# A change to a kernel

A Trainium2 kernel in raw Bass. Each change is traced through the code before it is run; then its result is given, and at the end why.

## The inputs

From the reference program:

~~~python
D_MODEL = 1024
BATCH = 1
SEQ = 256
DEPTH = 2
GLA_HEADS = 4
GLA_DK = 64
GLA_DV = 128
GLA_KEY = GLA_HEADS * GLA_DK
GLA_VAL = GLA_HEADS * GLA_DV
GATE_RANK = 16
GATE_NORMALIZER = 16.0
CHUNK = 64
CONV_CH = 512
CONV_WIDTH = 31
MIX_WIDTH = GLA_VAL + CONV_CH
IN_COLS = 2 * GLA_KEY + 2 * GLA_VAL + GATE_RANK + 2 * CONV_CH
D_FF = 2816
N_EXPERTS = 8
TOP_K = 2
N_DENSE = (DEPTH + 1) // 2
N_MOE = DEPTH // 2
EPS = 1e-6
kernel_name = "hybrid_gla_conformer_moe_trunk"
_drawn_inputs = setup_inputs
def setup_inputs(seed: int = 0) -> dict:
    key = jax.random.key(seed)
    ks = jax.random.split(key, 24)
    f32 = jnp.float32
    nrm = lambda k, s, sc: jax.random.normal(k, s, f32) * sc
    D = D_MODEL
    return {
        "x": jax.random.normal(ks[0], (BATCH, SEQ, D), f32),
        "ln1_w": 1.0 + nrm(ks[1], (DEPTH, D), 0.02),
        "w_in": nrm(ks[2], (DEPTH, D, IN_COLS), D ** -0.5),
        "w_gate_up": nrm(ks[3], (DEPTH, GATE_RANK, GLA_KEY), GATE_RANK ** -0.5),
        "b_gate": nrm(ks[4], (DEPTH, GLA_KEY), 0.1),
        "gla_norm_w": 1.0 + nrm(ks[5], (DEPTH, GLA_DV), 0.02),
        "conv_w": nrm(ks[6], (DEPTH, CONV_WIDTH, CONV_CH), CONV_WIDTH ** -0.5),
        "conv_b": nrm(ks[7], (DEPTH, CONV_CH), 0.02),
        "cn_w": 1.0 + nrm(ks[8], (DEPTH, CONV_CH), 0.02),
        "cn_b": nrm(ks[9], (DEPTH, CONV_CH), 0.02),
        "w_out": nrm(ks[10], (DEPTH, MIX_WIDTH, D), MIX_WIDTH ** -0.5),
        "ln2_w": 1.0 + nrm(ks[11], (DEPTH, D), 0.02),
        "wd_gate": nrm(ks[12], (N_DENSE, D, D_FF), D ** -0.5),
        "wd_up": nrm(ks[13], (N_DENSE, D, D_FF), D ** -0.5),
        "wd_down": nrm(ks[14], (N_DENSE, D_FF, D), D_FF ** -0.5),
        "w_router": nrm(ks[15], (N_MOE, D, N_EXPERTS), D ** -0.5),
        "we_gate": nrm(ks[16], (N_MOE, N_EXPERTS, D, D_FF), D ** -0.5),
        "we_up": nrm(ks[17], (N_MOE, N_EXPERTS, D, D_FF), D ** -0.5),
        "we_down": nrm(ks[18], (N_MOE, N_EXPERTS, D_FF, D), D_FF ** -0.5),
        "final_norm_w": 1.0 + nrm(ks[19], (D,), 0.02),
    }
def setup_inputs(seed=0):
    import zlib
    import numpy as np
    out = dict(_drawn_inputs(seed))
    spreads = {}
    factors = {}
    for name, (base, spread) in spreads.items():
        noise = np.random.default_rng([zlib.crc32(name.encode()), seed]).standard_normal(out[name].shape)
        drawn = base * np.exp(spread * noise) if base else spread * noise
        out[name] = __import__('jax').numpy.asarray(drawn.astype(out[name].dtype))
    for name, factor in factors.items():
        out[name] = (out[name] * factor).astype(out[name].dtype)
    return out
~~~

## The kernel

This version passes the check below. Parts that the changes do not touch are left out, as marked.

~~~python
from contextlib import ExitStack
import concourse.bass as bass
from concourse import mybir
F32 = mybir.dt.float32
F32R = mybir.dt.float32r
I32 = mybir.dt.int32
U8 = mybir.dt.uint8
ALU = mybir.AluOpType
ACT = mybir.ActivationFunctionType
AX = mybir.AxisListType.X
P = 128
UNIT = 2048
RAW = 11
# ... lines 14 to 17 left out
def trunk(nc, x, ln1_w, w_in, w_gate_up, b_gate, gla_norm_w, conv_w, conv_b, cn_w, cn_b, w_out,
          ln2_w, wd_gate, wd_up, wd_down, w_router, we_gate, we_up, we_down, final_norm_w, out):
    _, T, D = x.shape
    L, _, IN_COLS = w_in.shape
    RANK, KEY = w_gate_up.shape[1:]
    DV = gla_norm_w.shape[1]
# ... lines 24 to 27 left out
    FF = wd_gate.shape[2]
    NE = w_router.shape[2]
    TT, KD, CT, KT = T // P, D // P, CH // P, KEY // P
    HALF = D // 2
    assert (T, D, DK, DV, KEY, L) == (256, 1024, 64, P, 256, 2) and FF % 512 == 256 and NE == 8
# ... lines 33 to 41 left out
    N_MIX = N_IN + N_OUT
    CHUNKS = FF // 256
    N_FF = 3 * CHUNKS
    BASE = [0, N_MIX + N_FF]
    DENSE0 = N_MIX
    MOE0 = BASE[1] + N_MIX
    def number_of(l, name):
        return BASE[l] + ORDER[l].index(name)
    def used(n):
        for l in range(L):
            if BASE[l] <= n < BASE[l] + N_IN:
                return BASE[l] + DONE[l].index(ORDER[l][n - BASE[l]]) + 1
        return n + 1
    assert N_FF % RAW == 0 and N_FF % MOE_RING == 0
    EC = FF // 512 + 1
    plan = []
    for c in range(EC):
        parts = 2 if c < EC - 1 else 1
        plan += [("gate", c, p) for p in range(parts)] + [("up", c, p) for p in range(parts)]
        if c:
            plan += [("down", c - 1, 0), ("down", c - 1, 1)]
# ... lines 63 to 71 stand in the diff
    EXTRA = (2 * T) // (P + 1)
    ITEMS = NE + EXTRA
    DIAGS = 6
    ctx = ExitStack()
    with ctx:
        def sem(name):
            return ctx.enter_context(nc.semaphore(name))
        def on(stack):
            return lambda name, shape, dt=F32: stack.enter_context(nc.sbuf_tensor(name, shape, dt))
        sb = on(ctx)
        s_raw = ExitStack()
        raw = [on(s_raw)(f"raw{i}", [P, UNIT]) for i in range(RAW)]
# ... lines 84 to 86 left out
        X = sb("X", [P, TT, D])
# ... lines 88 to 159 left out
        eg = se("eg", [P, 512])
        eact = se("eact", [P, 512])
# ... lines 162 to 165 left out
        cur = se("cur", [P, TT])
        mark = se("mark", [P, TT, 3])
        slot_gate = se("slot_gate", [P, 1])
        picked = se("picked", [P, 3])
        rows_at = se("rows_at", [P, 1], I32)
        token_row = se("token_row", [P, T])
        started = se("started", [P, 3])
        rout = se("rout", [P, 24, TT, NE])
        before = se("before", [P, P])
        slot_no = se("slot_no", [P, P])
        s4.close()
# ... lines 177 to 182 stand in the diff
        rows_ready, lnw_ready = sem("rows_ready"), sem("lnw_ready")
        gr_ready, small_ready = sem("gr_ready"), sem("small_ready")
        hi_ready, lo_ready, unit_used = sem("hi_ready"), sem("lo_ready"), sem("unit_used")
        first_half_hi, first_half_lo = sem("first_half_hi"), sem("first_half_lo")
        pool_step, consts_ready, turned_rows, params_ready = sem("pool_step"), sem("consts_ready"), sem("turned_rows"), sem("params_ready")
        small_hi, small_lo, router_ready = sem("small_hi"), sem("small_lo"), sem("router_ready")
        squared, rooted, inverted, normed = sem("squared"), sem("rooted"), sem("inverted"), sem("normed")
        h_turned, t_hi_ready, t_lo_ready = sem("h_turned"), sem("t_hi_ready"), sem("t_lo_ready")
        tile_done = sem("tile_done")
        added = sem("added")
        half_done, half_added, x_turned, xT_ready = sem("half_done"), sem("half_added"), sem("x_turned"), sem("xT_ready")
        gr_done, gr_copied, logit_done = (sem(s) for s in ("gr_done", "gr_copied", "logit_done"))
        cgate_ready, cu_ready, pads_ready = (sem(s) for s in ("cgate_ready", "cu_ready", "pads_ready"))
        diag_ready, diag_used = sem("diag_ready"), sem("diag_used")
        conv_step = [sem(f"conv_step{c}") for c in range(CT)]
        gate_abs, gate_exp, gate_ln, gate_min, gate_sub, cum_ready = (sem(s) for s in ("gate_abs", "gate_exp", "gate_ln", "gate_min", "gate_sub", "cum_ready"))
        qk_ready, v_ready = sem("qk_ready"), sem("v_ready")
        dif_ready, decay_ready, qkE_ready, level_done, level_read = (sem(s) for s in (
            "dif_ready", "decay_ready", "qkE_ready", "level_done", "level_read"))
        coarse_read = sem("coarse_read")
        o_done, o_squared, o_summed, o_rooted, o_inverted, og_ready, o_gated, o_turned, mix_hi, mix_lo = (sem(s) for s in (
            "o_done", "o_squared", "o_summed", "o_rooted", "o_inverted", "og_ready", "o_gated", "o_turned", "mix_hi", "mix_lo"))
        c_summed, c_centred, c_squared, c_varied, c_rooted, c_inverted, c_scaled, c_silu, c_hi, c_lo = (sem(s) for s in (
            "c_summed", "c_centred", "c_squared", "c_varied", "c_rooted", "c_inverted", "c_scaled", "c_silu", "c_hi", "c_lo"))
        dgate_ready, dact_ready, dT_hi_ready, dT_lo_ready = (sem(s) for s in ("dgate_ready", "dact_ready", "dT_hi_ready", "dT_lo_ready"))
        counts_done, xs_half_ready, xs_lo_half_ready = sem("counts_done"), sem("xs_half_ready"), sem("xs_lo_half_ready")
        y_half_done, end_hi, end_lo, end_scaled, end_root = (sem(s) for s in ("y_half_done", "end_hi", "end_lo", "end_scaled", "end_root"))
        d_turned = sem("d_turned")
        logits_done, route_step, lead_exp, choice_ready, places_done, meta_ready, lead_ready = (sem(s) for s in (
            "logits_done", "route_step", "lead_exp", "choice_ready", "places_done", "meta_ready", "lead_ready"))
        cur_ready, sel_ready, gathered, xs_hi_ready, xs_lo_ready = (sem(s) for s in (
            "cur_ready", "sel_ready", "gathered", "xs_hi_ready", "xs_lo_ready"))
        picked_ready = sem("picked_ready")
        egate_ready, eact_ready, eT_done, eT_hi_ready, eT_lo_ready = (sem(s) for s in (
            "egate_ready", "eact_ready", "eT_done", "eT_hi_ready", "eT_lo_ready"))
        y_hi_ready, y_lo_ready, scattered, quad_added, selT_done, selT_ready = (sem(s) for s in (
            "y_hi_ready", "y_lo_ready", "scattered", "quad_added", "selT_done", "selT_ready"))
        out_stored = sem("out_stored")
        h_stored, rows_ready_at, xg_ready, xg_turned = sem("h_stored"), sem("rows_ready_at"), sem("xg_ready"), sem("xg_turned")
        rows_taken = sem("rows_taken")
# ... lines 223 to 226 left out
        zeros_stored, y_stored, y_loaded, y_summed, dest_ready = (sem(s) for s in (
# ... lines 228 to 243 left out
        def in_bank(name):
            return YB[:, 2 + "QK".index(name), :] if name in "QK" else WB[IN_BANK[name]]
        def turn_bank(j, q):
            return WB[TURN_BANKS[j][q]]
# ... lines 248 to 251 left out
        def hi_slot(n):
            return (n - MOE0) % (RING if n < MOE0 else MOE_RING)
        def hi_before(n):
            return n - (RING if n < MOE0 + MOE_RING else MOE_RING)
        wg_v = we_gate[0].rearrange("e (k p) f -> e p k f", p=P)
        wu_v = we_up[0].rearrange("e (k p) f -> e p k f", p=P)
        wd_v = we_down[0].rearrange("e (k p) n -> e p k n", p=P)
        @block.sync
        def _(sp):
            def small(l):
                sp.dma_start(tap_rows[0:TAPS * CT, l, :], conv_w[l].rearrange("w (c p) -> (w c) p", p=P)).then_inc(rows_ready, 16)
                for src, at0, k in ((b_gate, PV_BG, KT), (conv_b, PV_CB, CT), (cn_w, PV_CW, CT), (cn_b, PV_CBB, CT), (gla_norm_w, PV_GN, 1)):
                    r = l * NPV + at0
                    sp.dma_start(pv_rows[r:r + k, :], src[l].rearrange("(c p) -> c p", p=P)).then_inc(rows_ready, 16)
            for t in range(TT):
                sp.dma_start(X[:, t, :], x[0, P * t:P * (t + 1), :]).then_inc(x_ready[t], 16)
            def load(n, src, k):
                slot, _ = slot_use(n)
                if n >= RAW:
                    sp.wait_ge(unit_used, used(n - RAW))
                sp.dma_start(raw[slot][:].rearrange("p (k c) -> p k c", k=k), src).then_inc(raw_ready[slot], 16)
            def load_mixer(l):
                for j, name in enumerate(ORDER[l]):
                    c0 = IN_AT[name]
                    load(BASE[l] + j, w_in[l, :, c0:c0 + 256].rearrange("(k p) c -> p k c", p=P), 8)
                    if l == 0 and j == 0:
                        for layer in range(L):
                            sp.dma_start(gr_raw[:, layer], w_in[layer, :, OFF_R:OFF_R + RANK].rearrange("(k p) c -> p k c", p=P)).then_inc(gr_ready, 16)
                    if l == 0 and j == 1:
                        for layer in range(L):
                            small(layer)
                        sp.dma_start(pv_rows[L * NPV:L * NPV + KD, :], ln2_w[1].rearrange("(k p) -> k p", p=P)).then_inc(rows_ready, 16)
                        sp.dma_start(wgu[:], w_gate_up.rearrange("l r c -> r l c")).then_inc(small_ready, 16)
                        sp.dma_start(rt_raw[:], w_router[0].rearrange("(k p) e -> p k e", p=P)).then_inc(small_ready, 16)
# ... lines 286 to 293 left out
                    n += 2
                if c:
                    load(n, wd_down[0, 256 * (c - 1):256 * c, :].rearrange("(k p) n -> p k n", p=P), 2)
                    n += 1
            load_mixer(1)
            def load_expert(e, item):
                for u, (what, c, part) in enumerate(plan):
                    slot, _ = slot_use(MOE0 + u)
                    sp.wait_ge(unit_used, item * N_FF + (MOE0 + u - RAW + 1))
                    if what == "down":
                        k0 = 4 * c + 2 * part
# ... lines 305 to 314 stand in the diff
                load_expert(e, e)
            sp.wait_ge(meta_ready, 1)
            last = sp.value_load(meta[0:1, 0:1], min_val=NE - 1, max_val=ITEMS - 1)
            with sp.If(last > NE - 1):
                with sp.Fori(NE - 1, last) as k:
                    e = sp.value_load(meta[0:1, bass.ds(k - (NE - 2), 1)], min_val=0, max_val=NE - 1)
                    load_expert(e, k + 1)
            for t in range(TT):
                sp.wait_ge(normed, 4 * TT + [1, 3][t])
                sp.dma_start(out[0, P * t:P * (t + 1), :], h[:, t, :]).then_inc(out_stored, 16)
            sp.wait_ge(out_stored, 16 * TT)
# ... lines 326 to 410 left out
            last = pool.value_load(meta[0:1, 0:1], min_val=NE - 1, max_val=ITEMS - 1)
            with pool.If(last > NE - 1):
                with pool.Fori(NE - 1, last) as k:
                    fetch_rows(k + 1)
        @block.scalar
        def _(act):
            def hi(n, item=None):
                slot, use = slot_use(n)
                if item is None:
                    act.wait_ge(raw_ready[slot], 16 * use)
                    if hi_before(n) >= 0:
# ... lines 422 to 427 stand in the diff
            def preload(func):
                act.activation(idle[:, len(preloads):len(preloads) + 1], eps[:], func)
                preloads.append(func)
            def square(j, t, unread=None):
                act.activation(h[:, t, :] if unread is None else unread, X[:, t, :], ACT.Square, accum_out=ss[:, t:t + 1]).then_inc(squared, 1)
                act.wait_ge(squared, TT * j + t + 1)
                act.activation(rstd[:, t:t + 1], ss[:, t:t + 1], ACT.Sqrt, scale=1.0 / D, bias=eps[:]).then_inc(rooted, 1)
            def turned(j, t):
                for g in range(2):
                    q = 2 * t + g
                    act.wait_ge(h_turned, 4 * j + q + 1)
# ... lines 439 to 448 left out
            def mixer(l):
# ... lines 450 to 462 left out
                def coarse(n):
# ... lines 464 to 467 left out
                    for r in range(2):
                        bank = YB[:, 2 * (n % 2) + r, :]
                        if n == 0:
                            act.activation(attx[:, r].rearrange("p a i -> p (a i)"), bank[:, 0:2 * P], ACT.Copy).then_inc(coarse_read, 1)
                            continue
                        for p0 in range(0, P, 2 * s):
                            act.activation(att[p0:p0 + s, r, :, p0 + s:p0 + 2 * s],
                                           bank.rearrange("p (a i) -> p a i", i=P)[p0:p0 + s, :, p0 + s:p0 + 2 * s],
# ... lines 476 to 558 left out
                act.activation(acc[:, 3, :], WB[3][:, 0:T], ACT.Identity, bias=pv[:, l, PV_CB + 3:PV_CB + 4]).then_inc(conv_step[3], 1)
# ... lines 560 to 564 left out
                for t in range(TT):
                    tok = slice(P * t, P * (t + 1))
                    act.wait_ge(c_varied, TT * l + t + 1)
                    act.activation(c_rms[:, tok], WB[SQUARE_BANK[t]][:, 0:P], ACT.Sqrt, scale=1.0 / CH, bias=eps[:]).then_inc(c_rooted, 1)
# ... lines 569 to 584 left out
            act.wait_ge(raw_ready[0], 16)
            act.activation(w_hi[:, hi_slot(0), 0:UNIT // 2], raw[0][:, 0:UNIT // 2], ACT.Copy).then_inc(first_half_hi, 1)
            act.activation(w_hi[:, hi_slot(0), UNIT // 2:], raw[0][:, UNIT // 2:], ACT.Copy).then_inc(hi_ready, 1)
# ... lines 588 to 598 left out
            def dense_gate(c, n):
# ... lines 600 to 602 left out
                act.activation(dg[:], WB[c % 2][:], ACT.Silu).then_inc(dgate_ready, 1)
# ... lines 604 to 639 left out
            def xs_half(g, count):
                act.wait_ge(xg_turned, count)
                act.activation(xs_hi[:, 4 * g:4 * g + 4, :], WB[2 * g].rearrange("p (k j) -> p k j", k=4), ACT.Copy).then_inc(
# ... lines 643 to 645 left out
            def expert(i, prev, stored=True):
                preload(ACT.Silu)
                for u in range(N_FF):
                    if u >= 2:
                        hi(MOE0 + u, i)
                    if u == 2 and prev is not None:
                        act.wait_ge(unit_used, i * N_FF + MOE0)
# ... lines 653 to 659 left out
                    for c in range(EC):
                        if TURN[c] + 2 == u:
                            act.wait_ge(eT_done, i * EC + (c + 1))
                            w = 4 if c < EC - 1 else 2
                            act.activation(eT_hi[:, 0:w, :], YB[:, 3, 0:P * w].rearrange("p (f t) -> p f t", f=w), ACT.Copy).then_inc(eT_hi_ready, 1)
                        if GATE_END[c] + 2 == u:
                            act.wait_ge(unit_used, i * N_FF + (MOE0 + GATE_END[c] + 1))
                            act.wait_ge(eact_ready, i * EC + (c + 1))
                            w = 512 if c < EC - 1 else 256
                            act.activation(eg[:, 0:w], WB[c % 2][:, 0:w], ACT.Silu).then_inc(egate_ready, 1)
                    if LAST_UP + 2 == u:
                        act.wait_ge(unit_used, i * N_FF + (MOE0 + LAST_UP + 1))
                        for g in range(2):
                            xs_half(g, i + 1)
            def next_two(i):
                for u in range(2):
                    hi(MOE0 + N_FF + u, i)
# ... lines 677 to 687 left out
            for half in range(2):
                if half:
                    act.wait_ge(unit_used, (last + 1) * N_FF + MOE0)
# ... lines 691 to 701 left out
        def _(dve):
            def lo(n, item=None):
                slot, _ = slot_use(n)
                if item is None:
                    dve.wait_ge(hi_ready, n + 1)
                else:
                    dve.wait_ge(hi_ready, item * N_FF + (n + 1))
                dve.tensor_tensor(w_lo[slot][:], raw[slot][:], w_hi[:, hi_slot(n), :].bitcast(F32), ALU.subtract).then_inc(lo_ready, 1)
            def normalize(j, t):
# ... lines 711 to 719 left out
                dve.scalar_tensor_tensor(out=h[:, t, :], in0=X[:, t, :], scalar=rstd[:, t:t + 1], in1=weights,
                                         op0=ALU.mult, op1=ALU.mult).then_inc(normed, 1)
            def turned(j, t):
                for g in range(2):
                    q = 2 * t + g
                    dst = (slice(None), slice(4 * g, 4 * g + 4), slice(P * t, P * (t + 1)))
# ... lines 726 to 742 left out
            def mixer(l):
                b = BASE[l]
                def conv_input(g):
                    dve.wait_ge(cgate_ready, 2 * l + g + 1)
                    dve.wait_ge(pads_ready, 3 * (l + 1) + 1)
                    dve.tensor_tensor(cu[:, 2 * g:2 * g + 2, PAD:], cgate, in_bank(f"CA{g}").rearrange("p (c t) -> p c t", c=2),
                                      ALU.mult).then_inc(cu_ready, 1)
                done = [0]
                def conv(count):
                    for c, w in DVE_CONV[done[0]:done[0] + count]:
                        if w == 0:
                            dve.wait_ge(cu_ready, 2 * l + c // 2 + 1)
                            dve.tensor_scalar(acc[:, c, :], cu[:, c, 0:T], taps[:, l, 0, c:c + 1],
                                              pv[:, l, PV_CB + c:PV_CB + c + 1], ALU.mult, ALU.add).then_inc(conv_step[c], 1)
                        else:
                            dve.wait_ge(conv_step[c], STEPS[c] * l + w)
                            dve.scalar_tensor_tensor(out=acc[:, c, :], in0=cu[:, c, w:w + T], scalar=taps[:, l, w, c:c + 1],
                                                     in1=acc[:, c, :], op0=ALU.mult, op1=ALU.add).then_inc(conv_step[c], 1)
# ... lines 761 to 780 left out
                def decayed(n):
# ... lines 782 to 787 left out
                    dve.tensor_tensor(halves(qkE[n % 2], KT * T, s), halves(qk[:], KT * T, s), halves(Difs[:, n % 2], 0, s),
                                      ALU.mult).then_inc(qkE_ready, 1)
                def level_read_out(n):
# ... lines 791 to 795 left out
                    bank = 2 * (n % 2)
                    dve.copy_predicated(att[:].rearrange("p r a i -> p (r a) i"), masks[:, n - 1:n, :].broadcast_to([P, 4 * TT, P]),
                                        YB[:, bank:bank + 2, :].rearrange("p r (a i) -> p (r a) i", i=P)).then_inc(level_read, 1)
                if l:
                    lo(b + 4)
                if l == 0:
# ... lines 802 to 805 left out
                    dve.tensor_tensor(rt[:], rt_raw[:], YB[:, 2, ln_at:ln_at + KD].unsqueeze(2).broadcast_to([P, KD, NE]),
                                      ALU.mult).then_inc(router_ready, 1)
# ... lines 808 to 830 left out
                for k in range(KT):
                    for t in range(TT):
                        c = cum[:, k, P * t:P * (t + 1)]
                        ins = dve.tensor_tensor_scan(c, ones[:], c, 0.0, ALU.mult, ALU.add)
# ... lines 835 to 837 left out
                lo(b + 6)
                conv_input(0)
                conv(10)
                lo(b + 7)
# ... lines 842 to 847 left out
                lo(b + 8)
                decayed(2)
                differences(4)
                lo(b + 9)
# ... lines 852 to 855 left out
                lo(b + 10)
# ... lines 857 to 860 left out
                lo(b + 11)
# ... lines 862 to 876 left out
                lo(b + 12)
# ... lines 878 to 885 left out
                for t in range(TT):
                    for hd in range(HEADS):
                        a = HEADS * t + hd
                        gate = og.rearrange("p (g t c) -> p g t c", g=2, t=TT)[:, hd // 2, t, DV * (hd % 2):DV * (hd % 2 + 1)]
                        ins = dve.scalar_tensor_tensor(out=o_sq[:, DV * a:DV * (a + 1)], in0=WB[t][:, DV * hd:DV * (hd + 1)],
                                                       scalar=o_ss[:, a:a + 1], in1=gate, op0=ALU.mult, op1=ALU.mult)
# ... lines 892 to 894 left out
                dve.scalar_tensor_tensor(out=t_lo[:, 0:HEADS, :].rearrange("p h t -> p (h t)"),
                                         in0=o_banks(0), scalar=pv[:, l, PV_GN:PV_GN + 1],
                                         in1=t_hi[:, 0:HEADS, :].rearrange("p h t -> p (h t)").bitcast(F32),
                                         op0=ALU.mult, op1=ALU.subtract).then_inc(mix_lo, 1)
                lo(b + 13)
# ... lines 900 to 902 left out
                dve.tensor_tensor(acc[:, 2, :], acc[:, 2, :], WB[3][:, T:2 * T], ALU.add).then_inc(conv_step[2], 1)
                for t in range(TT):
                    tok = slice(P * t, P * (t + 1))
                    dve.wait_ge(c_summed, TT * l + t + 1)
                    dve.scalar_tensor_tensor(out=acc[:, :, tok], in0=WB[SUM_BANK[t]][:, 0:P].unsqueeze(1).broadcast_to([P, CT, P]),
                                             scalar=-1.0 / CH, in1=acc[:, :, tok], op0=ALU.mult, op1=ALU.add).then_inc(c_centred, 1)
                lo(b + N_MIX)
                for t in range(TT):
                    tok = slice(P * t, P * (t + 1))
# ... lines 912 to 914 left out
                    dve.tensor_tensor(acc[:, :, tok], acc[:, :, tok], c_rms[:, tok].unsqueeze(1).broadcast_to([P, CT, P]),
                                      ALU.mult).then_inc(c_scaled, 1)
                for t in range(TT):
                    tok = slice(P * t, P * (t + 1))
# ... lines 919 to 921 left out
                lo(b + N_MIX + 1)
# ... lines 923 to 925 left out
            for half, made, ready in ((0, first_half_hi, first_half_lo), (1, hi_ready, lo_ready)):
                part = slice(UNIT // 2 * half, UNIT // 2 * (half + 1))
                dve.wait_ge(made, 1)
                dve.tensor_tensor(w_lo[0][:, part], raw[0][:, part], w_hi[:, hi_slot(0), part].bitcast(F32), ALU.subtract).then_inc(ready, 1)
# ... lines 930 to 933 left out
            lo(1)
# ... lines 935 to 937 left out
            lo(d0 + 2)
            def dense_act(c, n):
# ... lines 940 to 943 left out
                dve.tensor_tensor(dact[:], dg[:], WB[2 + c % 2][:], ALU.mult).then_inc(dact_ready, 1)
# ... lines 945 to 951 left out
            for c in range(CHUNKS):
                while done < gate_at[c] + RING - d0:
                    lo(d0 + done)
                    done += 1
                dense_act(c, up_at[c])
                if c == CHUNKS - 1:
                    lo(d0 + done)
                    done += 1
                dense_turn(c)
            while done < N_FF + 4:
                lo(d0 + done)
# ... lines 963 to 973 left out
            for half in range(2):
                if half:
                    after_unit(MOE0 - 1)
                else:
                    dve.wait_ge(half_done, 1)
                part = X[:, 1, HALF * half:HALF * (half + 1)]
                dve.tensor_tensor(part, part, YB[:, 2 + half, :], ALU.add).then_inc([half_added, added][half], 1)
# ... lines 981 to 1000 left out
            def largest(values, k, onehot):
                step(dve.tensor_reduce(top[:, :, k], values, AX, ALU.max))
                step(dve.tensor_tensor(eq, values, each(top[:, :, k:k + 1]), ALU.is_equal))
                step(dve.tensor_tensor(score, eq, prefer, ALU.mult))
# ... lines 1005 to 1007 left out
            step(dve.scalar_tensor_tensor(out=l2, in0=first, scalar=NEG, in1=lg, op0=ALU.mult, op1=ALU.add))
# ... lines 1009 to 1011 left out
            dve.tensor_tensor(lead[:, :, 0], lead[:, :, 5], rstd[:], ALU.mult).then_inc(lead_ready, 1)
            dve.wait_ge(consts_ready, 6 + EXTRA)
            dve.wait_ge(places_done, 1)
            step(dve.scalar_tensor_tensor(out=place, in0=YB[:, 1, 0:TT * NE].rearrange("p (t e) -> p t e", t=TT), scalar=1.0,
                                          in1=chosen, op0=ALU.add, op1=ALU.mult))
# ... lines 1017 to 1020 left out
            step(dve.tensor_scalar(score, second, float(T), 1.0, ALU.mult, ALU.add))
# ... lines 1022 to 1025 left out
            step(dve.tensor_tensor(lead[:, :, 4], lead[:, :, 3], lead[:, :, 1], ALU.mult))
            step(dve.tensor_tensor(first, first, each(lead[:, :, 3:4]), ALU.mult))
            step(dve.tensor_tensor(second, second, each(lead[:, :, 4:5]), ALU.mult))
# ... lines 1029 to 1031 left out
            def select(item, count, plain=False):
                dve.tensor_copy(cur[:], slot_of[:, bass.ds(item, 1), :].rearrange("p o t -> p (o t)"))
                if plain:
                    dve.tensor_copy(mark[:, :, 2], dest_of[:, item, :])
                dve.tensor_copy(mark[:, :, 1], gate_of[:, bass.ds(item, 1), :].rearrange("p o t -> p (o t)")).then_inc(cur_ready, 1)
# ... lines 1037 to 1040 left out
            def take_picked(bank):
                dve.tensor_copy(picked[:], bank[:, 0:3]).then_inc(picked_ready, 1)
# ... lines 1043 to 1056 left out
            def y_part(count):
                dve.wait_ge(y_hi_ready, count)
                dve.scalar_tensor_tensor(out=y_lo, in0=YB[:, 0:2, :].rearrange("p a c -> p (a c)"), scalar=slot_gate[:],
                                         in1=y_hi.bitcast(F32), op0=ALU.mult, op1=ALU.subtract).then_inc(y_lo_ready, 1)
            def xs_part(count):
                for g, ready in enumerate((xs_half_ready, xs_hi_ready)):
                    half = slice(4 * g, 4 * g + 4)
                    dve.wait_ge(ready, count)
                    dve.tensor_tensor(xs_lo[:, half, :], WB[2 * g].rearrange("p (k j) -> p k j", k=4),
                                      xs_hi[:, half, :].bitcast(F32), ALU.subtract).then_inc([xs_lo_half_ready, xs_lo_ready][g], 1)
            def add_quad(r, count, bank):
# ... lines 1068 to 1071 left out
                dve.tensor_tensor(dst, dst, bank, ALU.add).then_inc(quad_added, 1)
            for g, ready in enumerate((xs_half_ready, xs_hi_ready)):
                half = slice(4 * g, 4 * g + 4)
# ... lines 1075 to 1078 left out
            take_picked(WB[1])
            dve.wait_ge(counts_done, 1)
            step(dve.tensor_scalar(over[:, 0, :], WB[2][:, 0:NE], float(P), None, ALU.is_gt))
            dve.memset(started[:, 0:1], 0.0).then_inc(eact_ready, 1)
# ... lines 1083 to 1093 left out
            def tables():
                step(dve.tensor_tensor_scan(rank[:, 0, :], ones[:, 0:NE], over[:, 0, :], 0.0, ALU.mult, ALU.add))
# ... lines 1096 to 1099 left out
                step(dve.tensor_tensor(pick, pick, over[:, 0:1, :].broadcast_to(shape3), ALU.mult))
                for table, values in ((slot_of, place), (gate_of, comb)):
                    for t in range(TT):
                        ins = dve.tensor_tensor(prod[:, t], values[:, t:t + 1, :].broadcast_to(shape3), pick, ALU.mult)
# ... lines 1104 to 1106 left out
                step(dve.tensor_tensor(prod[:, 0], prefer[:, 0:1, :].broadcast_to(shape3), pick, ALU.mult))
                step(dve.tensor_reduce(top[:, 0, 4:4 + EXTRA], prod[:, 0], AX, ALU.add))
                step(dve.tensor_scalar(top[:, 0, 4:4 + EXTRA], top[:, 0, 4:4 + EXTRA], -1.0, float(NE), ALU.mult, ALU.add))
                step(dve.tensor_scalar(meta[:, 1:1 + EXTRA], top[:, 0, 4:4 + EXTRA], float(NE - 1), None, ALU.min))
                dve.tensor_scalar(meta[:, 0:1], rank[:, 0:1, NE - 1], float(NE - 1), None, ALU.add).then_inc(meta_ready, 1)
            def expert(i, prev, stored=True):
                for u in range(N_FF):
                    if u >= 2:
                        lo(MOE0 + u, i)
# ... lines 1116 to 1119 left out
                    if stored and i == STORED and u in SUM_AT:
                        sum_rows(SUM_AT.index(u))
                    for r in range(4):
                        if not stored and SCATTER[r] + 2 == u:
                            add_quad(r, prev * 4 + (r + 1), YB[:, 2, :])
                    for c in range(EC):
                        if TURN[c] + 2 == u:
                            dve.wait_ge(eT_hi_ready, i * EC + (c + 1))
                            w = 4 if c < EC - 1 else 2
                            dve.tensor_tensor(eT_lo[:, 0:w, :], YB[:, 3, 0:P * w].rearrange("p (f t) -> p f t", f=w),
                                              eT_hi[:, 0:w, :].bitcast(F32), ALU.subtract).then_inc(eT_lo_ready, 1)
                        if UP_END[c] + 2 == u:
# ... lines 1132 to 1138 stand in the diff
                    if PICK + 2 == u:
                        dve.wait_ge(selT_done, i + 2)
                        take_picked(YB[:, 2, :])
                        dve.tensor_copy(rows_at[:], YB[:, 2, 0:1]).then_inc(rows_ready_at, 1)
                    if LAST_UP + 2 == u:
                        xs_part(i + 2)
            def next_two(i):
                for u in range(2):
                    lo(MOE0 + N_FF + u, i)
            for i in range(NE):
                if i == NE - 1:
# ... lines 1150 to 1158 left out
            for half in range(2):
                cols = slice(HALF * half, HALF * (half + 1))
                dve.wait_ge(end_hi, half + 1)
                dve.scalar_tensor_tensor(out=y_lo[:, cols], in0=YB[:, half, :], scalar=slot_gate[:], in1=y_hi[:, cols].bitcast(F32),
                                         op0=ALU.mult, op1=ALU.subtract).then_inc(end_lo, 1)
            for n, r in enumerate((0, 1, 2, 3)):
# ... lines 1165 to 1167 left out
                dve.tensor_tensor(dst, dst, WB[r], ALU.add).then_inc(quad_added, 1)
            dve.wait_ge(quad_added, last * 4 + 5)
            dve.tensor_tensor(h[:, 1, HALF:], X[:, 1, HALF:], lnw[:, HALF:], ALU.mult).then_inc(end_scaled, 1)
# ... lines 1171 to 1174 left out
            dve.scalar_tensor_tensor(out=h[:, 1, 0:HALF], in0=X[:, 1, 0:HALF], scalar=rstd[:, 1:2], in1=lnw[:, 0:HALF],
                                     op0=ALU.mult, op1=ALU.mult).then_inc(normed, 1)
        @block.tensor
        def _(pe):
            def unit(n, item=None):
                if item is None:
                    pe.wait_ge(hi_ready, n + 1)
                    pe.wait_ge(lo_ready, n + 1)
                else:
                    pe.wait_ge(hi_ready, item * N_FF + (n + 1))
                    pe.wait_ge(lo_ready, item * N_FF + (n + 1))
                return w_hi[:, hi_slot(n), :], w_lo[n % RAW][:]
            def channels_unit(n, bank, between=None):
                hi, lo = (w.rearrange("p (k c) -> p k c", k=KD) for w in unit(n))
                for f in range(2):
                    dst = bank[:, T * f:T * (f + 1)]
                    if f and between is not None:
                        between()
                    for k in range(KD):
                        cols = slice(P * f, P * (f + 1))
                        pe.matmul(dst, lo[:, k, cols], t_hi[:, k, :], start=(k == 0), stop=False)
# ... lines 1196 to 1206 left out
            def tokens_half(n, bank, t, j=None):
                if n == 0 and t == 0:
                    hi, lo = w_hi[:, hi_slot(0), :].rearrange("p (k c) -> p k c", k=KD), w_lo[0][:].rearrange("p (k c) -> p k c", k=KD)
                else:
                    hi, lo = (w.rearrange("p (k c) -> p k c", k=KD) for w in unit(n))
                dst = bank[:, 256 * t:256 * (t + 1)]
                for k in range(KD):
# ... lines 1214 to 1218 left out
                    tok = slice(P * t, P * (t + 1))
# ... lines 1220 to 1222 left out
                    pe.matmul(dst, t_hi[:, k, tok], lo[:, k, :], start=False, stop=False)
# ... lines 1224 to 1226 left out
            def tokens_unit(n, bank):
                for t in range(TT):
                    tokens_half(n, bank, t)
            def down_half(n, a_hi, a_lo, k0, t, first=False, last=False, between=None):
                hi, lo = (w.rearrange("p (k c) -> p k c", k=2) for w in unit(n))
                tok = slice(P * t, P * (t + 1))
                for k in range(2):
                    if k and between is not None:
                        between()
                    for a, w, s, e in ((a_hi, hi, True, False), (a_hi, lo, False, False), (a_lo, hi, False, True)):
                        for half in range(2):
                            ins = pe.matmul(YB[:, 2 * t + half, :], a[:, k0 + k, tok], w[:, k, HALF * half:HALF * (half + 1)],
# ... lines 1239 to 1243 left out
            def down_unit(n, a_hi, a_lo, k0, first, between=None, late=None):
                hi, lo = (w.rearrange("p (k c) -> p k c", k=2) for w in unit(n))
                for k in range(2):
                    for t in range(TT):
                        tok = slice(P * t, P * (t + 1))
# ... lines 1249 to 1252 left out
                        for a, w, s in ((a_hi, hi, True), (a_hi, lo, False), (a_lo, hi, False)):
                            for half in range(2):
                                ins = pe.matmul(YB[:, 2 * t + half, :], a[:, k0 + k, tok], w[:, k, HALF * half:HALF * (half + 1)],
                                                start=(first and k == 0 and s), stop=False)
                ins.then_inc(unit_used, 1)
            def last_two(j, n, parts):
                for i, (a_hi, a_lo, k0) in enumerate(parts):
# ... lines 1260 to 1265 left out
                    down_half(n + i, a_hi, a_lo, k0, 0, last=(i == 1))
# ... lines 1267 to 1273 left out
                for i, (a_hi, a_lo, k0) in enumerate(parts):
                    down_half(n + i, a_hi, a_lo, k0, 1, last=(i == 1), between=(lambda: turn_h(j, 0)) if i else None)
            def down_last(n, a_hi, a_lo, k0):
                hi, lo = (w.rearrange("p (k c) -> p k c", k=2) for w in unit(n))
                for half in range(2):
                    if half:
                        logits(0, 0)
                    for k in range(2):
                        for a, w in ((a_hi, hi), (a_hi, lo), (a_lo, hi)):
                            ins = pe.matmul(YB[:, 2 + half, :], a[:, k0 + k, P:T], w[:, k, HALF * half:HALF * (half + 1)],
# ... lines 1284 to 1315 left out
            def mixer(l):
# ... lines 1317 to 1329 left out
                def conv(count):
                    for c, w in PE_CONV[done[0]:done[0] + count]:
                        m = len(PE_CONV) * l + done[0]
                        bank = WB[3][:, 0:T] if c == 3 else WB[3][:, T:2 * T]
                        pe.wait_ge(diag_ready, m + 1)
                        pe.matmul(bank, diag[:, done[0] % DIAGS, :], cu[:, c, w:w + T], start=(w in (0, BY_VECTOR) and (c == 3) == (w == 0)),
                                  stop=(w == TAPS - 1)).then_inc(diag_used, 1)
                        done[0] += 1
                def level(n):
                    if n < 8:
                        pe.wait_ge(qkE_ready, 8 * l + n + 1)
                        src = qkE[n % 2]
                    else:
                        src = qk
# ... lines 1344 to 1347 left out
                    if n == 0:
                        pairs = [(hp, hp, slice(0, P), slice(P, T)) for hp in range(2)]
                    else:
                        pairs = [(2 * t + hp, hp, slice(P * t, P * (t + 1)), slice(P * t, P * (t + 1))) for t in range(TT) for hp in range(2)]
                    for place, hp, js, is_ in pairs:
                        for r in range(2):
                            rows = slice(DK * r, DK * (r + 1))
                            bank = YB[:, 2 * (n % 2) + r, :]
                            ins = pe.matmul(bank[:, P * place:P * (place + 1)], src[rows, 0, hp, js], src[rows, 1, hp, is_],
                                            start=True, stop=True)
                    ins.then_inc(level_done, 1)
                if l == 0:
# ... lines 1360 to 1364 left out
                    for half in range(2):
                        cols = slice(HALF * half, HALF * (half + 1))
# ... lines 1367 to 1420 left out
                for hd in range(HEADS):
                    hp, r = divmod(hd, 2)
                    vs = slice(DV * hd, DV * (hd + 1))
                    pe.matmul(WB[0][:, vs], att[:, r, hp, :], v[:, 0, vs], start=True, stop=True)
                    pe.matmul(WB[1][:, vs], attx[:, r, hp, :], v[:, 0, vs], start=True, stop=False)
                    ins = pe.matmul(WB[1][:, vs], att[:, r, 2 + hp, :], v[:, 1, vs], start=False, stop=True)
# ... lines 1427 to 1429 left out
                for hd in range(HEADS):
                    for t in range(TT):
                        a = HEADS * t + hd
                        c0 = T * (hd % 2) + P * t
                        ins = pe.transpose(WB[hd // 2][:, c0:c0 + P], o_sq[:, DV * a:DV * (a + 1)], ident[:])
# ... lines 1435 to 1438 left out
                def channel_sums(groups):
                    for t in range(TT):
                        for c in groups:
                            pe.wait_ge(conv_step[c], STEPS[c] * (l + 1))
                            ins = pe.matmul(WB[SUM_BANK[t]][:, 0:P], ones[:], acc[:, c, P * t:P * (t + 1)], start=(c == 0), stop=(c == 2))
# ... lines 1444 to 1446 left out
                for t in range(TT):
                    pe.wait_ge(c_squared, TT * l + t + 1)
                    for c in range(CT):
                        ins = pe.matmul(WB[SQUARE_BANK[t]][:, 0:P], ones[:], c_sq[:, T * c + P * t:T * c + P * (t + 1)],
# ... lines 1451 to 1464 left out
            tokens_half(n, WB[0], 0, 1)
            tokens_half(n + 1, WB[2], 0)
            turn_h(1, 1)
            tokens_half(n, WB[0], 1, 1)
            tokens_half(n + 1, WB[2], 1)
            n += 2
            for c in range(1, CHUNKS):
                if c >= 2:
                    pe.wait_ge(dact_ready, c - 1)
                channels_unit(n, WB[c % 2])
# ... lines 1475 to 1482 left out
                channels_unit(n + 1, WB[2 + c % 2])
# ... lines 1484 to 1491 left out
            def unread(count):
                hi, _ = unit(MOE0, 0)
                for _ in range(count):
                    pe.matmul(WB[0], hi[:, 0:P], hi[:, 0:512], start=True, stop=True)
# ... lines 1496 to 1506 left out
            pe.matmul(WB[2][:, 0:NE], ones[:], ch[:, 0, :], start=True, stop=False)
            pe.matmul(WB[2][:, 0:NE], ones[:], ch[:, 1, :], start=False, stop=True).then_inc(counts_done, 1)
            unread(2)
            def gather(g, bank):
                for k in range(4):
                    cs = slice(P * (4 * g + k), P * (4 * g + k + 1))
                    for t in range(TT):
                        ins = pe.matmul(bank[:, P * k:P * (k + 1)], h[:, t, cs], sel[:, t, :], start=(t == 0), stop=(t == TT - 1))
                ins.then_inc(gathered, 1)
            def scatter(r, bank):
                t, half = divmod(r, 2)
                cs = slice(HALF * half, HALF * (half + 1))
                tok = slice(P * t, P * (t + 1))
                pe.matmul(bank, selT[:, tok], y_hi[:, cs], start=True, stop=False)
                pe.matmul(bank, selT[:, tok], y_lo[:, cs], start=False, stop=True).then_inc(scattered, 1)
            def pick(bank):
                for t in range(TT):
                    ins = pe.matmul(bank[:, 0:3], sel[:, t, :], mark[:, t, :], start=(t == 0), stop=(t == TT - 1))
                ins.then_inc(selT_done, 1)
            pe.wait_ge(sel_ready, 1)
            gather(0, YB[:, 2, :])
            gather(1, YB[:, 3, :])
            pe.wait_ge(cur_ready, 1)
            pick(WB[1])
            def expert(i, prev, stored=True):
                for u, (what, c, part) in enumerate(plan):
                    if u < 2:
                        pe.wait_ge([xs_half_ready, xs_hi_ready][u], i + 1)
# ... lines 1535 to 1545 stand in the diff
                            ins = pe.matmul(bank, xs_lo[:, k0 + k, :], hi[:, k, :], start=False, stop=stop)
                    else:
                        if part == 0:
                            pe.wait_ge(eT_hi_ready, i * EC + (c + 1))
                            pe.wait_ge(eT_lo_ready, i * EC + (c + 1))
                        hi, lo = (w.rearrange("p (k c) -> p k c", k=2) for w in (hi, lo))
                        if u == N_FF - 1:
                            for half in range(2):
                                for k in range(2):
                                    for a, w in ((eT_hi, hi), (eT_hi, lo), (eT_lo, hi)):
                                        ins = pe.matmul(YB[:, half, :], a[:, k, :], w[:, k, HALF * half:HALF * (half + 1)],
                                                        start=False, stop=(k == 1 and a is eT_lo))
                                if half == 0:
                                    ins.then_inc(y_half_done, 1)
                        for k in range(2 if u < N_FF - 1 else 0):
                            f = 2 * part + k
                            first, last = c == 0 and f == 0, False
                            for a, w, s, e in ((eT_hi, hi, True, False), (eT_hi, lo, False, False), (eT_lo, hi, False, True)):
# ... lines 1564 to 1567 left out
                    if u in SCATTER and not stored:
                        r = SCATTER.index(u)
# ... lines 1570 to 1573 left out
                            pe.wait_ge(quad_added, prev * 4 + (r + 1))
                        scatter(r, YB[:, 2, :])
                    if u in TURN:
                        tc = TURN.index(u)
                        pe.wait_ge(eact_ready, i * EC + (tc + 2))
                        for f in range(4 if tc < EC - 1 else 2):
                            ins = pe.transpose(YB[:, 3, P * f:P * (f + 1)], eact[:, P * f:P * (f + 1)], ident[:])
                        ins.then_inc(eT_done, 1)
                    if u == PICK:
                        if not stored:
                            pe.wait_ge(quad_added, prev * 4 + 5)
# ... lines 1585 to 1591 stand in the diff
                                ins = pe.transpose(WB[2 * g][:, P * k:P * (k + 1)], xg[:, P * (4 * g + k):P * (4 * g + k + 1)], ident[:])
                        ins.then_inc(xg_turned, 1)
            for i in range(NE):
                if i == NE - 1:
                    pe.wait_ge(meta_ready, 1)
                    last = pe.value_load(meta[0:1, 0:1], min_val=NE - 1, max_val=ITEMS - 1)
                expert(i, i - 1 if i else None)
            with pe.If(last > NE - 1):
                with pe.Fori(NE - 1, last) as k:
                    expert(k + 1, k, False)
            for half in range(2):
                pe.wait_ge(end_hi, half + 1)
                pe.wait_ge(end_lo, half + 1)
                for t in range(TT):
                    scatter(2 * t + half, WB[2 * t + half])
# ... lines 1607 to 1622 left out
~~~

## The check

Each version is built for the chip and then run in the instruction-level simulator with its race detector on. The run must end, and the outputs must be finite and agree with the reference within bounds. A version can fail by a data race, a semaphore race, a deadlock, NaN or inf, wrong values, a read of memory that it has not written, or a refusal by the build. The simulator fills memory that was never written with NaN and refuses most reads of bytes that still belong to an earlier tile.

## Change 1, to the kernel above

~~~diff
--- before.py
+++ after.py
@@ -63,9 +63,10 @@
     plan += [("down", EC - 1, 0)]
     assert len(plan) == N_FF
     at = {what: u for u, what in enumerate(plan)}
-    GATE_END = [at["gate", c, 1 if c < EC - 1 else 0] for c in range(EC)]
+    LAST_UNITS = [at["gate", EC - 1, 0], at["up", EC - 1, 0]]
+    GATE_END = [at["gate", c, 1] for c in range(EC - 1)] + [LAST_UNITS[1]]
     UP_END = [at["up", c, 1 if c < EC - 1 else 0] for c in range(EC)]
-    TURN = [GATE_END[c + 1] for c in range(EC - 1)] + [at["down", EC - 2, 0]]
+    TURN = [GATE_END[c + 1] for c in range(EC - 2)] + [LAST_UNITS[0]] + [at["down", EC - 2, 0]]
     SCATTER = [2, 3, 4, 5]
     PICK, SEL_AT = 10, 7
     LAST_UP = UP_END[EC - 1]
@@ -177,6 +178,7 @@
         YB = ctx.enter_context(nc.psum_tensor("YB", [P, 4, 512], F32))
         WBS = ctx.enter_context(nc.psum_tensor("WBS", [P, 4, 512], F32))
         WB = [WBS[:, i, :] for i in range(4)]
+        last_up_ready = [sem(f"last_up_ready{i}") for i in range(2)]
         raw_ready = [sem(f"raw_ready{i}") for i in range(RAW)]
         x_ready = [sem(f"x_ready{t}") for t in range(TT)]
         first_lnw_ready, first_lnw_spread = sem("first_lnw_ready"), sem("first_lnw_spread")
@@ -305,10 +307,13 @@
                         src, k = wd_v[e, :, k0:k0 + 2, :], 2
                     else:
                         w = wg_v if what == "gate" else wu_v
-                        if c < EC - 1:
-                            src, k = w[e, :, 4 * part:4 * part + 4, 512 * c:512 * (c + 1)], 4
-                        else:
-                            src, k = w[e, :, :, 512 * c:FF], 8
+                        if u in LAST_UNITS:
+                            ks = slice(4 * LAST_UNITS.index(u), 4 * LAST_UNITS.index(u) + 4)
+                            both = raw[slot][:].rearrange("p (k c) -> p k c", k=4)
+                            sp.dma_start(both[:, :, 0:256], wg_v[e, :, ks, 512 * c:FF]).then_inc(raw_ready[slot], 16)
+                            sp.dma_start(both[:, :, 256:512], wu_v[e, :, ks, 512 * c:FF]).then_inc(last_up_ready[LAST_UNITS.index(u)], 16)
+                            continue
+                        src, k = w[e, :, 4 * part:4 * part + 4, 512 * c:512 * (c + 1)], 4
                     sp.dma_start(raw[slot][:].rearrange("p (k c) -> p k c", k=k), src).then_inc(raw_ready[slot], 16)
             sp.wait_ge(unit_used, used(MOE0 - RAW))
             for e in range(NE):
@@ -422,6 +427,8 @@
                         act.wait_ge(unit_used, used(hi_before(n)))
                 else:
                     act.wait_ge(raw_ready[slot], item * (16 * N_FF // RAW) + 16 * use)
+                    if n - MOE0 in LAST_UNITS:
+                        act.wait_ge(last_up_ready[LAST_UNITS.index(n - MOE0)], item * 16 + 16)
                     act.wait_ge(unit_used, item * N_FF + (n - MOE_RING + 1))
                 act.activation(w_hi[:, hi_slot(n), :], raw[slot][:], ACT.Copy).then_inc(hi_ready, 1)
             preloads = []
@@ -1132,7 +1139,8 @@
                             dve.wait_ge(egate_ready, i * EC + (c + 1))
                             dve.wait_ge(unit_used, i * N_FF + (MOE0 + UP_END[c] + 1))
                             w = 512 if c < EC - 1 else 256
-                            dve.tensor_tensor(eact[:, 0:w], eg[:, 0:w], WB[2 + c % 2][:, 0:w], ALU.mult).then_inc(eact_ready, 1)
+                            up = WB[2 + c % 2][:, 0:w] if c < EC - 1 else WB[c % 2][:, w:2 * w]
+                            dve.tensor_tensor(eact[:, 0:w], eg[:, 0:w], up, ALU.mult).then_inc(eact_ready, 1)
                     if SEL_AT == u:
                         turn_rows(i, stored and i < STORED)
                         select(i + 1, i + 2, stored and i < STORED)
@@ -1535,11 +1543,10 @@
                         pe.wait_ge([xs_lo_half_ready, xs_lo_ready][u], i + 1)
                     hi, lo = unit(MOE0 + u, i)
                     if what != "down":
-                        width, nk = (512, 4) if c < EC - 1 else (256, 8)
-                        k0 = 4 * part
-                        hi, lo = (w.rearrange("p (k c) -> p k c", k=nk) for w in (hi, lo))
-                        bank = WB[(0 if what == "gate" else 2) + c % 2][:, 0:width]
-                        for k in range(nk):
+                        k0 = 4 * (LAST_UNITS.index(u) if u in LAST_UNITS else part)
+                        hi, lo = (w.rearrange("p (k c) -> p k c", k=4) for w in (hi, lo))
+                        bank = WB[(0 if what == "gate" or u in LAST_UNITS else 2) + c % 2]
+                        for k in range(4):
                             start, stop = k0 + k == 0, k0 + k == KD - 1
                             pe.matmul(bank, xs_hi[:, k0 + k, :], hi[:, k, :], start=start, stop=False)
                             pe.matmul(bank, xs_hi[:, k0 + k, :], lo[:, k, :], start=False, stop=False)
@@ -1585,7 +1592,7 @@
                         pe.wait_ge(selT_ready, i + 1)
                         pe.wait_ge(sel_ready, i + 2)
                         pick(YB[:, 2, :])
-                    if u == GATE_END[EC - 1]:
+                    if u == LAST_UNITS[0]:
                         pe.wait_ge(xg_ready, i * 16 + 16)
                         for g in range(2):
                             for k in range(4):
~~~

### Trace

1. Hunks in order.
- Plan constants: `LAST_UNITS` is added, and `GATE_END` and `TURN` change for the last chunk.
- Semaphores: `last_up_ready[0..1]` are new.
- Sync queue: the two last gate/up units are loaded by two DMAs each, half gate columns and half up columns, into `raw[slot]`, incrementing `raw_ready[slot]` and `last_up_ready[i]`.
- ScalarE `hi`: one more wait for those units.
- VectorE `eact`: the last chunk's up operand moves from `WB[3][:, 0:256]` to `WB[1][:, 256:512]`.
- TensorE: every gate/up unit is now 4 k-blocks of 512 columns; both last units go to `WB[1]`.
- TensorE: the xg transposes are keyed on `LAST_UNITS[0]`.

2. Constants. FF = 2816 gives EC = 6, N_FF = 33. The plan is:
- c=0: units 0-3.
- c=1: 4-7, then down 8-9.
- c=2: 10-13, then down 14-15.
- c=3: 16-19, then down 20-21.
- c=4: 22-25, then down 26-27.
- c=5: gate 28, up 29, down 30-31.
- Final down: 32.

So LAST_UNITS = [28, 29]. GATE_END goes from [1,5,11,17,23,28] to [1,5,11,17,23,29]. UP_END = [3,7,13,19,25,29] is unchanged. TURN = [5,11,17,23] + [28] + [30], the same six values as before. LAST_UP stays 29. Only the last silu moves, from ScalarE trip 30 to trip 31.

3. Loads. For u=28, `ks` = 0:4; for u=29, 4:8. `both` is [128, 4, 512], and each destination `both[:, :, 0:256]` and `both[:, :, 256:512]` is [128, 4, 256]. The source `wg_v[e, :, ks, 2560:2816]` is [128, 4, 256]. Shapes agree, the halves are disjoint, and together they fill all 2048 elements. Partitions are stepped by dim 0 only. The `continue` skips the common DMA, so `raw_ready[slot]` still gets one 16 per unit, three per slot per item (33/11), matching `item * (16 * N_FF // RAW)`. Does the second DMA overwrite bytes still being read? Both follow `sp.wait_ge(unit_used, item * N_FF + (MOE0 + u - RAW + 1))`, and TensorE's unit waits `hi_ready` and `lo_ready`, so the raw readers of the old unit are done.

4. Is the second DMA's landing known to the readers? `raw_ready[slot]` is incremented only by the first of the two DMAs, so a wait on `raw_ready` alone would be insufficient. ScalarE waits `last_up_ready[...]` for `item * 16 + 16`: 16 at item 0, 64 at item 3, 128 at item 7, and the same expression in the runtime loop. VectorE reads raw only after `hi_ready`, which ScalarE raises after both waits. The test `n - MOE0 in LAST_UNITS` is false for `next_two`, where n - MOE0 is 33 or 34, and true for each `hi(MOE0 + 28, i)` and `hi(MOE0 + 29, i)`.

5. Could item i+1's increment satisfy item i's wait, two DMAs sharing one semaphore in flight? Item i+1's unit 28 load needs its unit 17 used. That needs item i's unit 28 to have been used, hence its `hi_ready`, hence ScalarE past the wait. The increments are ordered. Each of the two units has its own semaphore, so units 28 and 29 in flight together do not mix.

6. TensorE arithmetic. For u<28 gate/up, k0 = 4*part, four blocks, 512 columns: the same as before. For 28: k0=0, k 0..3, `start` true on block 0. For 29: k0=4, `stop` true at k0+k = 7. Both name `WB[0 + 5 % 2]` = `WB[1]`. One start clears the bank's bits; every matmul writes all 512 columns, so the gate and up sums are one group and no second `first_mm` clears the first. Output is 512 fp32, exactly one bank. Columns 0:256 hold gate, 256:512 hold up, summed over all eight k blocks.

7. Is `WB[1]` free at u=28? Its previous contents are gate chunk 3, read by silu at ScalarE trip 19. The TURN block at u=23 waits `eact_ready` at i*6 + 5. With the initial memset increment, that is eact of chunk 3, which follows its silu. Free.
Between units 28 and 29 TensorE writes YB bank 3 by the turn, and `WB[0]` and `WB[2]` by the xg transposes, never `WB[1]`.

8. Are `WB[0]` and `WB[2]` free for the xg transposes at u=28? TURN at 28 precedes them in the loop body and waits i*6 + 6: eact of chunk 4, the reader of `WB[2]`, after silu 4 read `WB[0]`. Closed.

9. Readers of `WB[1]`. ScalarE at trip 31 waits `unit_used` for MOE0 + 30, which covers unit 29, then reads columns 0:256. VectorE at trip 31 waits `egate_ready` i*6 + 6 and the same `unit_used`, then reads 256:512. Two engines now read one bank, and the PSUM page says even read with read collides. Here egate is incremented by the silu itself, so VectorE starts after ScalarE's read completes. VectorE has one PSUM input, `eg` being SBUF.
ScalarE's next reads, `xs_half`, are of banks 0 and 2, so they cannot meet VectorE in bank 1.

10. Next writer of `WB[1]`: item i+1, u=4. TURN at u=30 waits i*6 + 7, eact of chunk 5, which is the final reader. The final scatter into `WB` also lies after this. Closed.

11. Deadlock from the later silu? The chain at the tail:
- ScalarE trip 30 needs `eT_done` of chunk 4, made by TensorE at u=28, which needs eact 4 from VectorE trip 27.
- TensorE unit 30 needs hi/lo 30 and eT 4, both from trip 30.
- TensorE then stops in TURN at u=30 for eact 5.
- VectorE trip 31 does `lo(31)`, needing `hi(31)`, which needs an older ring unit. MOE_RING's value is left out, but the lead of two units, with the assert `N_FF % MOE_RING == 0` and N_FF = 33 odd, forces at least 3, so at most unit 28 is required.
- ScalarE trip 31 waits unit 29 used (already so), `eact_ready` i*6 + 6 (trip 27), and runs silu; eact 5 follows.
- TensorE turns chunk 5, and trip 32 makes `hi(32)` and eT 5, where `hi(32)` needs at most unit 29.

In trip 31 `xs_half` comes after the silu and waits `xg_turned`, made at u=28. That needs `xg_ready`, whose production this change leaves alone. No cycle.

12. Overwrites of `eg` and `eact`. Silu 5 waits eact 4, the last reader of `eg`. Eact 5 overwrites `eact` after VectorE trip 30 waited `eT_hi_ready` for chunk 4, which follows the transposes. `xs_hi` is overwritten at trip 31 after unit 29 is used, its last reader.

13. Resources. The printed semaphores number about 140 with the two new ones, with few lines hidden, against the 256 on the core, of which some are reserved. No SBUF or PSUM is added. `LAST_UNITS`, `last_up_ready`, `wg_v` and `wu_v` are defined before use. Lines 1116-1119 and 653-659 are left out and are not judged.

14. No fault was found. The riskiest access is the pair of readers in `WB[1]`, closed by `dve.wait_ge(egate_ready, i * EC + (c + 1))`; next is the second DMA's landing, closed by the added ScalarE wait. The forecast is a pass.

Verdict before the run: it passes the check (chance of passing: 91 in 100).

### Result

The version passed the check. It also gave the right result on a Trainium2 chip.

## Why change 1 passed

A near version failed with a semaphore race:

~~~text
SemaphoreRace: Activation (I-1967) waits for semaphore $100 last_up_ready >= 16, which can be met by SP (I-241) (incremented it to 16) and also by SP (I-244) (incremented it to 32): on hardware the wait may pass after either.
~~~

From that version to this one:

~~~diff
--- before.py
+++ after.py
@@ -179,5 +179,5 @@
         WBS = ctx.enter_context(nc.psum_tensor("WBS", [P, 4, 512], F32))
         WB = [WBS[:, i, :] for i in range(4)]
-        last_up_ready = sem("last_up_ready")
+        last_up_ready = [sem(f"last_up_ready{i}") for i in range(2)]
         raw_ready = [sem(f"raw_ready{i}") for i in range(RAW)]
         x_ready = [sem(f"x_ready{t}") for t in range(TT)]
@@ -312,5 +312,5 @@
                             both = raw[slot][:].rearrange("p (k c) -> p k c", k=4)
                             sp.dma_start(both[:, :, 0:256], wg_v[e, :, ks, 512 * c:FF]).then_inc(raw_ready[slot], 16)
-                            sp.dma_start(both[:, :, 256:512], wu_v[e, :, ks, 512 * c:FF]).then_inc(last_up_ready, 16)
+                            sp.dma_start(both[:, :, 256:512], wu_v[e, :, ks, 512 * c:FF]).then_inc(last_up_ready[LAST_UNITS.index(u)], 16)
                             continue
                         src, k = w[e, :, 4 * part:4 * part + 4, 512 * c:512 * (c + 1)], 4
@@ -429,5 +429,5 @@
                     act.wait_ge(raw_ready[slot], item * (16 * N_FF // RAW) + 16 * use)
                     if n - MOE0 in LAST_UNITS:
-                        act.wait_ge(last_up_ready, item * 32 + 16 * (LAST_UNITS.index(n - MOE0) + 1))
+                        act.wait_ge(last_up_ready[LAST_UNITS.index(n - MOE0)], item * 16 + 16)
                     act.wait_ge(unit_used, item * N_FF + (n - MOE_RING + 1))
                 act.activation(w_hi[:, hi_slot(n), :], raw[slot][:], ACT.Copy).then_inc(hi_ready, 1)
~~~

The place most likely to break is the pair of DMAs that now fills one `raw[slot]`. ScalarE must know that both halves have landed, and units 28 and 29 can be in flight together: their loads wait only for units 17 and 18 to be used.

The near version used one `last_up_ready` for both units. Its message names that: the wait for `>= 16`, meant for unit 28, could be met by SP (I-241), which raised it to 16, or by SP (I-244), which raised it to 32. I-244 is likely unit 29's up-half DMA. Nothing orders the two. The rule is in the Trainium skill's DMA page: a DMA's increments come from engines that finish independently, so two in-flight DMAs sharing a semaphore can fill each other's count.

Here `.then_inc(last_up_ready[LAST_UNITS.index(u)], 16)` and the wait `item * 16 + 16` give each unit its own semaphore. The next increment on either one belongs to the next item. Its load waits for that item's unit 17 or 18, which TensorE uses only after this item's unit 28 or 29. That needs `hi_ready`, hence ScalarE past the wait. `raw_ready[slot]` is per slot and still gets one increment per unit.

The trace in hindsight. Step 5 decided it: consecutive items are ordered on each semaphore, and units 28 and 29 "do not mix". The plan indices, the `eact_ready` counts and the 140 printed semaphores recount correctly.

Step 11 leans on `MOE_RING`, whose value is left out, and infers at least 3; step 13 leaves further omitted lines unjudged. The passing simulator run settles the doubts about build limits for this version, and those about deadlock on the paths that it executed. The separate chip run gave the right result.

To carry over. When a load is split into two DMAs and the second gets a new semaphore, check whether the next load's DMA on that semaphore can be issued before the first wait has passed. If it can, and nothing orders its increment after the increments that the wait counts, a cumulative threshold does not tell which one landed.
